# A change to a kernel

A Trainium2 kernel in Tile. Each change is traced through the code before it is run; then its result is given, and at the end why.

## The inputs

From the reference program:

~~~python
D_MODEL = 1024
BATCH = 1
SEQ = 512
DEPTH = 1
N_MIXERS = 4
CHUNK = 64
CONV_K = 5
PLE_DIM = 256
GDN_QK_HEADS = 8
GDN_V_HEADS = 16
GDN_HEAD_DIM = 128
GDN_KEY_WIDTH = GDN_QK_HEADS * GDN_HEAD_DIM
GDN_VAL_WIDTH = GDN_V_HEADS * GDN_HEAD_DIM
GDN_CONV_CH = 2 * GDN_KEY_WIDTH + GDN_VAL_WIDTH
GDN_IN = GDN_CONV_CH + GDN_VAL_WIDTH + 4 * GDN_V_HEADS
M2_D_INNER = 2 * D_MODEL
M2_HEAD_DIM = 64
M2_HEADS = M2_D_INNER // M2_HEAD_DIM
M2_GROUPS = 4
M2_HEADS_PER_GROUP = M2_HEADS // M2_GROUPS
M2_STATE = 128
M2_CONV_CH = M2_D_INNER + 2 * M2_GROUPS * M2_STATE
M2_IN = M2_D_INNER + M2_CONV_CH + 2 * M2_HEADS
HG_EXPAND = 128
HG_HEADS = D_MODEL // HG_EXPAND
HG_WIDTH = HG_HEADS * HG_EXPAND
HG_IN = 5 * HG_WIDTH
GLA_HEADS = 4
GLA_KEY_WIDTH = D_MODEL // 2
GLA_VAL_WIDTH = D_MODEL
GLA_K = GLA_KEY_WIDTH // GLA_HEADS
GLA_V = GLA_VAL_WIDTH // GLA_HEADS
GLA_GATE_RANK = 16
GLA_GATE_TEMP = 16.0
GLA_IN = 2 * GLA_KEY_WIDTH + 2 * GLA_VAL_WIDTH + 2 * GLA_GATE_RANK
~~~

The reference program's inputs, by name, type and shape:

~~~text
x: float32 [1, 512, 1024]
p: float32 [1, 1, 512, 256]
gdn_w_in: float32 [1, 1024, 6208]
gdn_conv_w: float32 [1, 5, 4096]
gdn_a_log: float32 [1, 2, 16]
gdn_dt_bias: float32 [1, 2, 16]
gdn_norm_w: float32 [1, 128]
gdn_w_out: float32 [1, 2048, 1024]
m2_w_in: float32 [0, 1024, 5184]
m2_conv_w: float32 [0, 5, 3072]
m2_conv_b: float32 [0, 3072]
m2_a_log: float32 [0, 2, 32]
m2_dt_bias: float32 [0, 2, 32]
m2_d: float32 [0, 32]
m2_norm_w: float32 [0, 2048]
m2_w_out: float32 [0, 2048, 1024]
hg_w_in: float32 [0, 1024, 5120]
hg_lb_logits: float32 [1, 1024]
hg_norm_w: float32 [0, 128]
hg_w_out: float32 [0, 1024, 1024]
gla_w_in: float32 [0, 1024, 3104]
gla_w_gk: float32 [0, 2, 16, 512]
gla_b_gk: float32 [0, 2, 512]
gla_norm_w: float32 [0, 256]
gla_w_out: float32 [0, 1024, 1024]
ln_g: float32 [1, 2, 1024]
ln_b: float32 [1, 2, 1024]
moe_w_group: float32 [1, 1024, 4]
moe_b_group: float32 [1, 4]
moe_w_router: float32 [1, 1024, 32]
moe_b_router: float32 [1, 32]
moe_w_gate: float32 [1, 4, 8, 1024, 256]
moe_w_up: float32 [1, 4, 8, 1024, 256]
moe_w_down: float32 [1, 4, 8, 256, 1024]
pe_w_gate: float32 [1, 1024, 1024]
pe_w_proj: float32 [1, 256, 1024]
~~~

## The kernel

This version passes the check below. Parts that the changes do not touch are left out, as marked.

~~~python
from contextlib import ExitStack
import concourse.bass as bass
import concourse.tile as tile
from concourse import mybir
from concourse._compat import with_exitstack
F32 = mybir.dt.float32
F32R = mybir.dt.float32r
BF16 = mybir.dt.bfloat16
I32 = mybir.dt.int32
AF = mybir.ActivationFunctionType
OP = mybir.AluOpType
AX = mybir.AxisListType
PSUM = bass.MemoryType.PSUM
P = 128
S = 512
D = 1024
KT = 8
NC_ = 4
NH = 16
NP = 8
ALPHA = 2.0 ** 0.25
# ... lines 22 to 45 stand in the diff
    V, A, G, T = nc.vector, nc.scalar, nc.gpsimd, nc.tensor
    consts = ctx.enter_context(tc.tile_pool(name="consts", bufs=1, side="left"))
    psum = ctx.enter_context(tc.tile_pool(name="psum", bufs=2, space=PSUM))
    def PT(shape, tag):
        return psum.tile(shape, F32, name=tag, bufs=1 if tag in ("pmisc", "ps3") else 2)
    ENG = mybir.EngineType
    tl, tr = ExitStack(), ExitStack()
    cst = consts.tile([P, 6, P], F32, name="cst")
    nc.sync.dma_start(cst, a["cst"])
    ident, UI, US, LI, LS, ones = (cst[:, i, :] for i in range(6))
# ... lines 56 to 66 stand in the diff
    big = tl.enter_context(tc.tile_pool(name="big", bufs=1, side="left"))
    wp = tl.enter_context(tc.tile_pool(name="wp", bufs=4, side="left"))
    hd = tr.enter_context(tc.tile_pool(name="hd", bufs=4, side="right"))
    wk = tr.enter_context(tc.tile_pool(name="wk", bufs=2, side="right"))
    dramp = ctx.enter_context(tc.tile_pool(name="dramp", bufs=1, space=bass.MemoryType.DRAM))
    ab_pool = tl.enter_context(tc.tile_pool(name="ab_pool", bufs=2, side="left"))
    sol = tl.enter_context(tc.tile_pool(name="sol", bufs=1, side="left"))
    xr2 = [ab_pool.tile([P, 4, S], F32, name="E") for _ in range(2)]
    xh = big.tile([P, KT, S], F32R, name="xh")
    xl = big.tile([P, KT, S], F32R, name="xl")
    wab = wp.tile([P, KT, 64], F32, name="wr", bufs=2)
    nc.sync.dma_start(wab, a["w_ab"])
    pab = psum.tile([P, NC_, 64], F32, name="pmisc", bufs=1)
    for kt in range(KT):
        xr = xr2[kt // 4][:, kt % 4]
        nc.sync.dma_start(xr, a["xT"][:, kt, :])
        A.activation(xh[:, kt], xr, AF.Copy)
        V.tensor_tensor(xl[:, kt], xr, xh[:, kt].bitcast(F32), op=OP.subtract)
        for c in range(NC_):
            T.matmul(pab[:, c, :], xr[:, c * P:(c + 1) * P], wab[:, kt, :],
                     start=(kt == 0 and c == 0), stop=(kt == KT - 1), skip_group_check=True)
    sm = tr.enter_context(tc.tile_pool(name="sm", bufs=1, side="right"))
    def sq(n, shape=(P, NC_, 32)):
        return sm.tile(list(shape), F32, name=n)
# ... lines 91 to 93 left out
    A.activation(beta, pab[:, :, 32:64], AF.Exp, scale=-1.0)
    V.tensor_scalar(beta, beta, 1.0, None, op0=OP.add)
    V.reciprocal(beta, beta)
    tmp4 = wk.tile([P, 4, NC_, 32], F32, name="zs")
    e1, u1, d1, m1 = (tmp4[:, i] for i in range(4))
    A.activation(e1, ax, AF.Abs)
    A.activation(e1, e1, AF.Exp, scale=-1.0)
    V.tensor_scalar(u1, e1, 1.0, None, op0=OP.add)
# ... lines 102 to 104 left out
    V.tensor_scalar(m1, d1, 0.0, None, op0=OP.is_equal)
    V.tensor_add(d1, d1, m1)
    V.reciprocal(d1, d1)
# ... lines 108 to 110 left out
    V.tensor_scalar(ax, ax, 0.0, None, op0=OP.max)
# ... lines 112 to 119 left out
    pg = psum.tile([P, 3, NC_, 32], F32, name="pmisc", bufs=1)
    for d in range(2):
        r = g.rearrange("p c (d h) -> p d c h", d=2)[:, d]
        for i, m in enumerate(((UI, LI), (LS, US), (ones, ones))):
# ... lines 124 to 129 left out
    ptg = psum.tile([32, NC_, P], F32, name="pmisc", bufs=1)
    for c in range(NC_):
        T.transpose(ptg[:, c], gc[:, c], ident)
    gcT = wk.tile([32, NC_, P], F32, name="zs")
# ... lines 134 to 148 left out
    for q in range(4):
        s = slice(32 * q, 32 * q + 32)
        V.tensor_copy(negb[s, 0], negm[s, q // 2, s])
    nq2 = sq("nq2", (P, NC_, NP))
    nk2 = sq("nk2", (P, NC_, NP))
    rk2 = sq("rk2", (P, NC_, NP))
    nk = sq("nk", (P, NC_, NP))
# ... lines 156 to 167 stand in the diff
            wr = wp.tile([P, 4, P], F32, name="wr", bufs=2)
            nc.sync.dma_start(wr, src[:, k0:k0 + 4])
            wh = wp.tile([P, 4, P], F32R, name="wh", bufs=BW)
# ... lines 171 to 198 stand in the diff
        for c in range(NC_):
            T.transpose(pt[:, c], kcm[p][:, c * P:(c + 1) * P], ident)
        ktm[p] = hd.tile([P, NC_, P], F32, name="ktm", bufs=BK)
        A.activation(ktm[p], pt, AF.Copy)
        scr = wk.tile([P, P], F32, name="scr")
        for c in range(NC_):
            A.activation(scr, ktm[p][:, c], AF.Square, accum_out=nk2[:, c, p:p + 1])
        pk = psum.tile([P, NC_, P], F32, name="pmisc", bufs=1)
        for c in range(NC_):
            kc = kcm[p][:, c * P:(c + 1) * P]
# ... lines 209 to 216 stand in the diff
        for c in range(NC_):
            T.transpose(pt[:, c], qcm[p][:, c * P:(c + 1) * P], ident)
        scr = wk.tile([P, P], F32, name="scr")
        for c in range(NC_):
            A.activation(scr, pt[:, c], AF.Square, accum_out=nq2[:, c, p:p + 1])
        pk = psum.tile([P, NC_, P], F32, name="pmisc", bufs=1)
        for c in range(NC_):
            T.matmul(pk[:, c], kcm[p][:, c * P:(c + 1) * P], qcm[p][:, c * P:(c + 1) * P],
# ... lines 225 to 246 stand in the diff
                V.tensor_mul(sc[:, :, hs], beta[:, :, hs], rk2[:, :, ps])
                V.tensor_mul(scd[:, :, hs], sc[:, :, hs], egr[:, :, hs])
    def pre(qt):
        Nc = sol.tile([P, 32, 32], F32, name="N")
        for q in range(4):
            u0, t0 = 16 * (q // 2) + 4 * qt, 64 * (q % 2)
            nc.sync.dma_start(Nc[32 * q:32 * q + 32].rearrange("p (h c w) i -> p h c (w i)", h=4, c=4),
                              gcd[u0:u0 + 4, :, t0:t0 + 64][None].to_broadcast([32, 4, NC_, 64]))
        G.tensor_tensor(Nc, Nc, gcj[:, 4 * qt:4 * qt + 4].rearrange("p h c w -> p (h c w)")[:, :, None]
                        .to_broadcast([P, 32, 32]), op=OP.subtract)
        G.tensor_tensor(Nc, Nc, negb.to_broadcast([P, 32, 32]), op=OP.add)
        A.activation(Nc, Nc, AF.Exp)
        return Nc
    def solve(qt, Nc):
        kkc = sol.tile([P, 2, NC_, 2, 32], F32, name="kkc")
        nsc = sol.tile([P, 4, NC_, 2], F32, name="nsc")
        def gather(d, w, s, q):
            for pl in range(2):
                COPY[GE[(2 * d + w + pl) % len(GE)]](kkc[q, pl, :, w], kk[2 * qt + pl][s, :, s])
            V.tensor_scalar(nsc[q, :, :, w], sc[s, :, 16 * d + 4 * qt:16 * d + 4 * qt + 4]
                            .rearrange("p c h -> p h c"), -1.0, None, op0=OP.mult)
        diag(gather)
        for pl in range(2):
            N2 = Nc[:, 16 * pl:16 * pl + 16].rearrange("p (e c w) i -> p e (c w i)", e=2, c=4)
            V.tensor_tensor(N2, N2, kkc[:, pl:pl + 1].rearrange("p o c w i -> p o (c w i)").to_broadcast([P, 2, 256]),
                            op=OP.mult)
        V.tensor_tensor(Nc, Nc, nsc.rearrange("p h c w -> p (h c w)")[:, :, None].to_broadcast([P, 32, 32]),
                        op=OP.mult)
        X = sol.tile([P, 32, 32], F32, name="YT")
        tmp = sol.tile([P, 16 * 16], F32, name="tmp")
        Ni = Nc.rearrange("p u i -> p i u")
        V.transpose(X[:64], Ni[:64])
        V.transpose(X[64:].rearrange("p a b -> p b a"), Ni[64:])
        G.memset(X.rearrange("p a b -> p (a b)")[:, 0:1024:33], 1.0)
# ... lines 281 to 289 stand in the diff
        Tc = sol.tile([P, 32, 32], F32, name="N")
        Xt = X.rearrange("p a b -> p b a")
        Ei, Ti = Ec.rearrange("p u i -> p i u"), Tc.rearrange("p u i -> p i u")
        V.transpose(Ei[:64], X[:64])
        V.transpose(Ei[64:], Xt[64:])
        V.transpose(Ti[:64], Xt[:64])
        V.transpose(Ti[64:], X[64:])
        T32 = sol.tile([P, NC_, 4, 32], F32, name="T32")
        T64 = sol.tile([P, NC_, 4, 64], F32, name="T64")
        def back(d, w, s, q):
            b = s.start // 32
            src = Tc[q].rearrange("p (h c w) i -> p w c h i", h=4, c=4)[:, w]
            if b % 2 == d:
                V.tensor_copy(T32[s], src)
            if b // 2 == d:
                o = 32 * w
                V.tensor_copy(T64[s, :, :, o:o + 32], src)
                if w == d:
# ... lines 308 to 316 stand in the diff
            for cc in range(2):
                c = c0[d] + cc
                dc = wk.tile([P, 4, P], F32, name="dc", bufs=3)
                nc.sync.dma_start(dc, gcd[u0:u0 + 4, c, :][None].to_broadcast([P, 4, P]))
                G.tensor_tensor(dc, dc, negm[:, d:d + 1].to_broadcast([P, 4, P]), op=OP.add)
                for u in range(4):
                    A.activation(dc[:, u], dc[:, u], AF.Exp, bias=ngc[:, c, u0 + u:u0 + u + 1])
                for pl in range(2):
                    p = 2 * qt + pl
                    k = 8 * d + 4 * cc + 2 * pl
                    G.tensor_tensor(AT[:, k:k + 2], dc[:, 2 * pl:2 * pl + 2],
                                    kq[p][:, c:c + 1].to_broadcast([P, 2, P]), op=OP.mult)
                    for e in range(2):
# ... lines 330 to 335 stand in the diff
        diag(back)
# ... lines 337 to 342 stand in the diff
            for u in range(8):
                for b in range(2):
                    f, s = blocks(d, b)
                    T.matmul(pq[s, 8 * d + u], E[f, 8 * d + u, s], T32[f, c0[d] + u // 4, u % 4],
                             start=True, stop=True, skip_group_check=True)
        for d in range(2):
            ds = slice(8 * d, 8 * d + 8)
# ... lines 350 to 355 stand in the diff
            for u in range(8 * d, 8 * d + 8):
                for b in range(2):
                    f, s = blocks(d, b)
                    T.matmul(pe[f, u], Q[s, u], E[s, u, s], start=True, stop=True, skip_group_check=True)
                    if b == d:
                        T.matmul(pt[s, u], E[s, u, s], Q[s, u], start=True, stop=True, skip_group_check=True)
        for d in range(2):
            ds = slice(8 * d, 8 * d + 8)
            for b in range(2):
                f, s = blocks(d, b)
                A.activation(E[f, ds, s], pe[f, ds], AF.Copy)
                if b == d:
# ... lines 368 to 373 stand in the diff
        for d, (f, s) in enumerate(fs):
            for u in range(8):
# ... lines 376 to 391 stand in the diff
        for n in (2 * hf, 2 * hf + 1):
            last = n == NC_ - 1
            for pl in range(2):
                for d in range(2):
                    c = n if d == 0 else NC_ - 1 - n
                    fresh = n < 2
                    p = 2 * qt + pl
# ... lines 399 to 402 left out
                    if n:
                        p1 = psum.tile([P, 2, 2, P], F32, name="ps1")
                        T.matmul(p1[:, 0], kcm[p][:, cs], st[p, d], start=True, stop=True, skip_group_check=True)
                        T.matmul(p1[:, 1], qcm[p][:, cs], st[p, d], start=True, stop=True, skip_group_check=True)
                        r = wk.tile([P, 2, P], F32, name="r", bufs=3)
                        for e in range(2):
                            V.scalar_tensor_tensor(r[:, e], p1[:, 0, e], negc[:, c, h0 + e:h0 + e + 1],
                                                   nv[p][:, c, e], op0=OP.mult, op1=OP.add)
                        for e in range(2):
                            ec = egc[:, c, h0 + e:h0 + e + 1]
                            if fresh:
                                A.activation(oa[:, e], p1[:, 1, e], AF.Copy, scale=ec)
                            else:
                                V.scalar_tensor_tensor(oa[:, e], p1[:, 1, e], ec, oa[:, e], op0=OP.mult, op1=OP.add)
                    else:
                        r = nv[p][:, c]
                    p2 = psum.tile([P, 2, P], F32, name="ps2")
                    for e in range(2):
                        T.matmul(p2[:, e], E[:, us + e], r[:, e], start=True, stop=True, skip_group_check=True)
                    w = wk.tile([P, 2, P], F32, name="w", bufs=3)
                    wd = wk.tile([P, 2, P], F32, name="wd", bufs=3)
                    if not last:
                        V.tensor_tensor(wd, p2, scd[:, c, h0:h0 + 2, None].to_broadcast([P, 2, P]), op=OP.mult)
                    for e in range(2):
                        A.activation(w[:, e], p2[:, e], AF.Copy, scale=sc[:, c, h0 + e:h0 + e + 1])
                    if not last:
                        p4 = psum.tile([P, 2, P], F32, name="ps2")
                        T.matmul(p4, ktm[p][:, c], wd, start=True, stop=True)
                        s2 = wk.tile([P, 2, P], F32, name="st", bufs=6)
# ... lines 432 to 435 left out
                        else:
                            A.activation(s2, p4, AF.Copy)
                        st[p, d] = s2
                    p3 = psum.tile([P, 2, P], F32, name="ps3", bufs=1)
                    for e in range(2):
                        T.matmul(p3[:, e], AT[:, us + e], w[:, e], start=True, stop=True, skip_group_check=True)
                    if n == 0:
# ... lines 443 to 448 stand in the diff
    def finish(p, sink=None):
        oa = oacc[p]
        ms = wk.tile([P, NC_, 2], F32, name="ms")
        scr = wk.tile([P, P], F32, name="scr")
# ... lines 453 to 467 stand in the diff
            pt = psum.tile([P, NC_, P], F32, name="pmisc", bufs=1)
            for c in range(NC_):
                T.transpose(pt[:, c], oa[:, c, e], ident)
            zs = wk.tile([P, S], F32, name="zs")
            nc.sync.dma_start(zs, z_dram[h])
            V.scalar_tensor_tensor(zs, pt.rearrange("p c t -> p (c t)"), nw, zs, op0=OP.mult, op1=OP.mult)
            if sink is None:
                nc.sync.dma_start(oz_dram[h], zs)
            else:
# ... lines 477 to 570 stand in the diff
    p1 = e1.enter_context(tc.tile_pool(name="p1", bufs=1, side="left", reuse_waits="tile"))
    ROW = per.tile([P, 528], F32, name="ROW")
    nc.sync.dma_start(ROW, a["rows"].to_broadcast([P, 528]))
    DESC, Q1, IO256, IO512 = ROW[:, 0:8], ROW[:, 8:16], ROW[:, 16:272], ROW[:, 16:528]
    VAL = per.tile([P, 8, 3], F32, name="VAL")
    nc.sync.dma_start(VAL, a["val"])
    x1 = per.tile([P, NC_, D], F32, name="x1")
    last_in = [nc.sync.dma_start(x1, xacc_d)]
    oh4 = p1.tile([P, 4, S], F32R, name="oh4")
    ol4 = p1.tile([P, 4, S], F32R, name="ol4")
    woh = p1.tile([P, 4, D], F32R, name="woh")
    wol = p1.tile([P, 4, D], F32R, name="wol")
    for h in range(4):
        for n in range(2):
            ns = slice(512 * n, 512 * n + 512)
            wr = p1.tile([P, 512], F32, name="wor", bufs=2)
            last_in.append(nc.sync.dma_start(wr, a["w_out2"][h][:, ns]))
            A.activation(woh[:, h, ns], wr, AF.Copy)
            V.tensor_tensor(wol[:, h, ns], wr, woh[:, h, ns].bitcast(F32), op=OP.subtract)
    for p in (6, 7):
        finish(p, [(oh4[:, 2 * (p - 6) + e], ol4[:, 2 * (p - 6) + e]) for e in range(2)])
# ... lines 592 to 596 left out
    x1d = dramp.tile([S, D], F32, name="x1d")
    def layernorm(dst, src, gb, pool):
        bs = pool.tile([P, 2, 6], F32, name="bs", bufs=2)
        for j in range(2):
            V.bn_stats(bs[:, j], src[:, j * 512:(j + 1) * 512])
# ... lines 602 to 605 left out
        V.tensor_scalar(t.bitcast(I32), x.bitcast(I32), 1, None, op0=OP.arith_shift_right)
        V.tensor_scalar(y.bitcast(I32), t.bitcast(I32), -1.0, float(0x5F3759DF), op0=OP.mult, op1=OP.add)
        V.tensor_scalar(x, x, -0.5, None, op0=OP.mult)
        for _ in range(3):
            V.scalar_tensor_tensor(t, y, x, y, op0=OP.mult, op1=OP.mult)
            V.scalar_tensor_tensor(y, t, 1.5, y, op0=OP.add, op1=OP.mult)
        V.scalar_tensor_tensor(dst, src, mv[:, 0:1], gb[:, 0], op0=OP.subtract, op1=OP.mult)
        V.scalar_tensor_tensor(dst, dst, y, gb[:, 1], op0=OP.mult, op1=OP.add)
# ... lines 614 to 616 left out
    last_in.append(nc.sync.dma_start(lng, a["ln"][:, 0:2].to_broadcast([P, 2, D])))
    wr = rx.tile([P, KT, 36], F32, name="wr")
# ... lines 619 to 622 left out
    for i, c in enumerate((1, 2, 0, 3)):
        ps = [PT([P, 512], "ps1" if i % 2 else "pin") for _ in range(2)]
        for h in range(4):
            for n in range(2):
                for k, (l, r) in enumerate(((oh4, woh), (oh4, wol), (ol4, woh))):
                    T.matmul(ps[n], l[:, h, c * P:(c + 1) * P], r[:, h, 512 * n:512 * n + 512],
                             start=(h == 0 and k == 0), stop=(h == 3 and k == 2))
        for n in range(2):
            V.tensor_tensor(x1[:, c, 512 * n:512 * n + 512], x1[:, c, 512 * n:512 * n + 512], ps[n], op=OP.add)
        layernorm(x1[:, c], x1[:, c], lng, rx)
        xT = rx.tile([P, KT, P], F32, name="xT", bufs=2)
        for n in range(2):
            pt = PT([P, 4, P], "pmisc")
            for k in range(4):
                kt = 4 * n + k
                T.transpose(pt[:, k], x1[:, c, kt * P:(kt + 1) * P], ident)
            A.activation(xT[:, 4 * n:4 * n + 4], pt, AF.Copy)
        for kt in range(KT):
            T.matmul(plg[:, c], xT[:, kt], wr[:, kt], start=(kt == 0), stop=(kt == KT - 1),
                     skip_group_check=True)
        nc.sync.dma_start(x1d[c * P:(c + 1) * P, :], x1[:, c])
        A.activation(x1[:, c], x1[:, c], AF.Copy, scale=ALPHA)
    if dbg is not None and "x1" in dbg:
# ... lines 646 to 648 left out
    def rtile(shape, name, dt=F32, pool=None):
        return (pool or rt).tile([P] + list(shape), dt, name=name)
    lg = rtile((NC_, 36), "lg")
    V.tensor_tensor(lg, plg, br.to_broadcast([P, NC_, 36]), op=OP.add)
# ... lines 653 to 655 left out
    def first_max(src, n, nm):
        mx = rtile((NC_, 1), "mx" + nm)
        V.tensor_reduce(mx[:, :, 0], src, axis=AX.X, op=OP.max)
        oh = rtile((NC_, n), "oh" + nm)
        V.tensor_tensor(oh, src, mx.to_broadcast([P, NC_, n]), op=OP.is_equal)
        V.tensor_tensor(oh, oh, DESC[:, None, 8 - n:8].to_broadcast([P, NC_, n]), op=OP.mult)
        km = rtile((NC_, 1), "km" + nm)
        V.tensor_reduce(km[:, :, 0], oh, axis=AX.X, op=OP.max)
        V.tensor_tensor(oh, oh, km.to_broadcast([P, NC_, n]), op=OP.is_equal)
        return mx, oh
# ... lines 666 to 669 left out
    V.tensor_reduce(el, et, axis=AX.X, op=OP.add)
# ... lines 671 to 674 left out
    for k, o in enumerate((oh1, oh2)):
# ... lines 676 to 692 left out
    ci = rtile((1, 32), "ci", I32)
    V.tensor_scalar(ci, prk[:, NC_:], 1.0, -1.0, op0=OP.max, op1=OP.add)
    V.tensor_scalar(ci, ci, 5, None, op0=OP.arith_shift_right)
    pre = rtile((1, 32), "pre")
    V.memset(pre[:, :, 0:8], 0.0)
    V.tensor_copy(pre[:, :, 8:32], ci[:, :, 0:24])
    for g_ in (2, 3):
        V.tensor_add(pre[:, :, 8 * g_:8 * g_ + 8], pre[:, :, 8 * g_:8 * g_ + 8], pre[:, :, 8 * g_ - 8:8 * g_])
    def of_token(tab, nm, tmp):
        r = rtile((2, NC_), nm)
        V.tensor_tensor(tmp, OH, tab[:, None].to_broadcast([P, 2, NC_, 32]), op=OP.mult)
        V.tensor_reduce(r, tmp, axis=AX.X, op=OP.add)
# ... lines 705 to 708 left out
    tpre = of_token(pre.to_broadcast([P, NC_, 32]), "tpre", t32b)
# ... lines 710 to 712 left out
    for k, o in enumerate((oh1, oh2)):
        V.tensor_tensor(t8, o, IO32[:, None, 0:8].to_broadcast([P, NC_, 8]), op=OP.mult)
        V.tensor_reduce(tq[:, k], t8, axis=AX.X, op=OP.add)
        if k == 0:
            V.tensor_tensor(t8[:, :, 0:4], ohg, IO32[:, None, 0:4].to_broadcast([P, NC_, 4]), op=OP.mult)
            V.tensor_reduce(tg[:, 0], t8[:, :, 0:4], axis=AX.X, op=OP.add)
            V.tensor_copy(tg[:, 1], tg[:, 0])
    ri = rtile((2, NC_), "ri", I32)
    V.tensor_copy(ri, rank)
    bi = rtile((2, 2, NC_), "bi", I32)
    V.tensor_scalar(bi[:, 0], ri, 5, None, op0=OP.arith_shift_right)
# ... lines 724 to 728 left out
    V.scalar_tensor_tensor(sel, b_, 3.0, tpre, op0=OP.add, op1=OP.add)
    dsel = rtile((2, NC_), "dsel")
    V.tensor_sub(dsel, tg, sel)
    V.scalar_tensor_tensor(dsel, b_, 0.0, dsel, op0=OP.is_equal, op1=OP.mult)
    V.tensor_add(sel, sel, dsel)
    main = rtile((2, NC_), "main")
    V.tensor_scalar(main, sel, 8.0, None, op0=OP.is_lt)
    sl = rtile((2, NC_), "sl")
    V.scalar_tensor_tensor(sl, sel, 32.0, u_, op0=OP.mult, op1=OP.add)
    gid = rtile((2, NC_), "gid")
    V.scalar_tensor_tensor(gid, tq, 256.0, sl, op0=OP.mult, op1=OP.add)
    V.scalar_tensor_tensor(gid, gid, 1.0, main, op0=OP.add, op1=OP.mult)
    sq_ = per.tile([P, 8, 8], F32, name="sq_")
    V.tensor_tensor(sq_, gid.rearrange("p k c -> p (k c)")[:, None, :].to_broadcast([P, 8, 8]),
                    Q1[:, :, None].to_broadcast([P, 8, 8]), op=OP.subtract)
    jf = rtile((8, 4, 3), "jf")
    V.tensor_tensor(jf, IO32[:, None, 0:4, None].to_broadcast([P, 8, 4, 3]),
                    pre[:, 0].rearrange("p (g q) -> p q g", g=4)[:, :, None, 1:4].to_broadcast([P, 8, 4, 3]),
                    op=OP.is_ge)
    jr = rtile((8, 4), "jr")
    V.tensor_reduce(jr, jf, axis=AX.X, op=OP.add)
    jsel = per.tile([P, 8, 4], I32, name="jsel")
# ... lines 751 to 753 left out
    V.tensor_tensor(ge, gl, gm.to_broadcast([P, NC_, 4]), op=OP.subtract)
# ... lines 755 to 759 left out
    V.tensor_reduce(gp[:, :, 0], ge, axis=AX.X, op=OP.add)
    den = rtile((NC_, 1), "den")
    V.scalar_tensor_tensor(den, e2, 1.0, gp, op0=OP.add, op1=OP.mult)
    V.reciprocal(cw[:, 0], den[:, :, 0])
# ... lines 764 to 772 left out
    def table(hot, cols, nm):
# ... lines 774 to 783 left out
        gi = per.tile([P, 16], I32, name="gi" + nm)
# ... lines 785 to 787 left out
        V.scalar_tensor_tensor(gf, yf, 1.0e5, gf, op0=OP.mult, op1=OP.add)
# ... lines 789 to 796 left out
        V.tensor_scalar(sec, sel, 4.0, None, op0=OP.is_ge)
# ... lines 798 to 800 left out
        V.scalar_tensor_tensor(col, tq, 2.0, sec, op0=OP.mult, op1=OP.add)
        V.scalar_tensor_tensor(col, col, 1.0, main, op0=OP.add, op1=OP.mult)
# ... lines 803 to 811 left out
    def table_over():
        lim = rtile((1, 32), "lim")
        V.tensor_scalar(lim, pre, -32.0, 160.0, op0=OP.mult, op1=OP.add)
        V.tensor_scalar(lim, lim, 32.0, None, op0=OP.max)
        nb = rtile((1, 32), "nb")
        V.tensor_sub(nb, cnt, lim)
        nbi = rtile((1, 32), "nbi", I32)
        V.tensor_scalar(nbi, nb, 0.0, 127.0, op0=OP.max, op1=OP.add)
        V.tensor_scalar(nbi, nbi, 7, None, op0=OP.arith_shift_right)
# ... lines 821 to 831 left out
        ntot = per.tile([P, 1], I32, name="ntot")
# ... lines 833 to 840 left out
        V.tensor_reduce(ef, le, axis=AX.X, op=OP.add)
        ei = rtile((NL,), "ei", I32)
        V.tensor_copy(ei, ef)
        elist = per.tile([P, 2, NL], I32, name="elist")
        V.tensor_scalar(elist[:, 0], ei, 7, None, op0=OP.bitwise_and)
        V.tensor_scalar(elist[:, 1], ei, 3, None, op0=OP.arith_shift_right)
# ... lines 847 to 849 left out
        oi = rtile((2, 2, NC_), "oi", I32)
        V.tensor_copy(oi[:, 0], tlim)
        V.tensor_scalar(oi[:, 1], oi[:, 0], 127, None, op0=OP.bitwise_and)
        V.tensor_scalar(oi[:, 0], oi[:, 0], 7, None, op0=OP.arith_shift_right)
# ... lines 854 to 865 left out
    with tc.tile_pool(name="pjp", bufs=1, side="left", reuse_waits="tile") as pjp:
        pT = pjp.tile([P, 2, S], F32, name="pT")
# ... lines 868 to 870 left out
        for c in range(NC_):
            pj = pjp.tile([P, D], F32, name="pj", bufs=2)
            for n in range(2):
                ps = PT([P, 512], "pin")
                for f in range(2):
                    T.matmul(ps, pT[:, f, c * P:(c + 1) * P], wpj[:, f, 512 * n:512 * n + 512],
                             start=(f == 0), stop=(f == 1))
                A.activation(pj[:, 512 * n:512 * n + 512], ps, AF.Copy)
# ... lines 879 to 881 left out
    ek = t2.enter_context(tc.tile_pool(name="ek", bufs=2, side="left", reuse_waits="tile"))
# ... lines 883 to 889 left out
    def flip_x(xg):
        xgT = ek.tile([P, KT, 256], F32, name="xgT")
        def part(k2):
            pt = PT([P, 2, 256], "ps3" if k2 % 2 else "pmisc")
            for i in range(2):
                for t in range(2):
                    T.transpose(pt[:, i, t * P:(t + 1) * P], xg[:, t, (2 * k2 + i) * P:(2 * k2 + i + 1) * P], ident)
            A.activation(xgT[:, 2 * k2:2 * k2 + 2], pt, AF.Copy)
        return xgT, [lambda k2=k2: part(k2) for k2 in range(4)]
    def stage(w, js):
        ws = ek.tile([P, 4, 512], F32, name="ws", bufs=WS)
        for p in range(4):
            src = w[:, bass.ds(js[p], 1)]
            if ROLE[p] == ENG.DVE:
                V.tensor_copy(ws[:, p:p + 1], src)
            else:
                A.activation(ws[:, p:p + 1], src, AF.Copy)
        return ws
    def quad(ps, l, w, first, last):
        for j in range(4):
            T.matmul(ps[32 * j:32 * j + 32], l[:, 32 * j:32 * j + 32], w[:, j], start=first, stop=last,
# ... lines 911 to 914 left out
    def act(pg):
        h = ek.tile([P, 256], F32, name="h")
        A.activation(h, pg[:, 0:256], AF.Silu)
        V.tensor_mul(h, h, pg[:, 256:512])
        return h
    def flip_h(h):
        pt = PT([P, 2, P], "pmisc")
        for f in range(2):
            T.transpose(pt[:, f], h[:, f * P:(f + 1) * P], ident)
        hT = ek.tile([P, 2, P], F32, name="hT", bufs=4)
        A.activation(hT, pt, AF.Copy)
        return hT
    def load_gu(q, kt):
        w = ring.tile([P, 4, 512], F32, name="w")
        i = nc.sync.dma_start(w, a["w_gu"][q, kt])
        if q == 0 and kt == 0:
            for j in last_in:
                after(i, j)
# ... lines 933 to 937 left out
    def up(q, xgT, js, fill):
        pg = [PT([P, 512], "ps1" if q % 2 else "pin") for _ in range(2)]
        ws = stage(gu[0], js)
        for kt in range(KT):
            w, s_ = gu[kt], ws
            if kt < KT - 1:
                ws = stage(gu[kt + 1], js)
            quad(pg[0], xgT[:, kt, 0:P], w, kt == 0, kt == KT - 1)
            quad(pg[1], xgT[:, kt, P:2 * P], s_, kt == 0, kt == KT - 1)
            if q < 7:
                gu[kt] = load_gu(q + 1, kt)
            if fill:
                fill.pop(0)()
        return pg
    def slots(q):
        oh = e2.tile([P, 2, 512], F32R, name="oh", bufs=1)
        for t in range(2):
            V.tensor_scalar(oh[:, t], IO512, gfm[:, 2 * q + t:2 * q + t + 1], None, op0=OP.is_equal)
        return oh
    def down(q, hT, js, fill):
        ys = []
        ws = stage(dn[0, 0], js)
        for n in range(2):
            py = [PT([P, 512], "ps2") for _ in range(2)]
            for f in range(2):
                w, s_ = dn[n, f], ws
                if n + f < 2:
                    ws = stage(dn[NF[2 * n + f + 1]], js)
# ... lines 966 to 971 left out
            for t in range(2):
                A.activation(y[:, t, 0], py[t], AF.Copy)
                V.tensor_tensor(y[:, t, 1], py[t], y[:, t, 0].bitcast(F32), op=OP.subtract)
            ys.append(y)
            if fill:
                fill.pop(0)()
        return ys
    def combine(oh, y, c, tag):
        pc = PT([P, 512], tag)
        for t in range(2):
            for i in range(2):
                T.matmul(pc, oh[:, t, c * P:(c + 1) * P], y[:, t, i], start=(t + i == 0), stop=(t + i == 2))
# ... lines 984 to 987 left out
    def overflow():
        nv_ = nc.values_load(ntot[0:1, 0:1], min_val=0, max_val=NL)
        with tc.For_i(0, nv_, 1) as i:
            q = nc.values_load(elist[0:1, 0, bass.ds(i, 1)], min_val=0, max_val=7)
            j = nc.values_load(elist[0:1, 1, bass.ds(i, 1)], min_val=0, max_val=3)
            ii = per.tile([P, 1], I32, name="ii")
# ... lines 994 to 1001 left out
            xt = ek.tile([P, 4, 512], F32, name="ws", bufs=WS)
            for n in range(2):
                pt = PT([P, 4, P], "pmisc")
                for k in range(4):
                    T.transpose(pt[:, k], xg[:, (4 * n + k) * P:(4 * n + k + 1) * P], ident)
                A.activation(xt[:, n].rearrange("p (k t) -> p k t", k=4), pt, AF.Copy)
            pg = PT([P, 512], "ps2")
            for k4 in range(2):
                w = ek.tile([P, 4, 512], F32, name="ws", bufs=WS)
                for k in range(4):
                    kt = 4 * k4 + k
                    nc.sync.dma_start(w[:, k:k + 1], a["w_gu"][bass.ds(q, 1), kt, :, bass.ds(j, 1)]
                                      .rearrange("o p j f -> (o p) j f"))
                    T.matmul(pg, xt[:, k4, k * P:(k + 1) * P], w[:, k], start=(kt == 0), stop=(kt == KT - 1))
            hT = flip_h(act(pg))
            w = ek.tile([P, 4, 512], F32, name="ws", bufs=WS)
# ... lines 1018 to 1025 left out
            oh = e2.tile([P, 2, 512], F32, name="oh", bufs=1)
            for k in range(2):
                V.tensor_scalar(oh[:, k], IO512, ff[:, k:k + 1], None, op0=OP.is_equal)
            for c in range(NC_):
                for n in range(2):
                    ns = slice(512 * n, 512 * n + 512)
                    for k in range(2):
                        pc = PT([P, 512], "ps2")
                        T.matmul(pc, oh[:, k, c * P:(c + 1) * P], y[:, ns], start=True, stop=True)
                        V.scalar_tensor_tensor(z[:, c, ns], pc, cw[:, k, c:c + 1], z[:, c, ns], op0=OP.mult,
                                               op1=OP.add)
    NF = [(n, f) for n in range(2) for f in range(2)]
    gu = [load_gu(0, kt) for kt in range(KT)]
# ... lines 1039 to 1044 left out
    e2 = t2.enter_context(tc.tile_pool(name="e2", bufs=1, side="left", reuse_waits="tile"))
    xgT, parts = flip_x(xg.pop(0))
    for f in parts:
        f()
    overflow()
    xg.append(fetch(1))
    jss = [quad_js(0)]
    fill = []
    for q in range(8):
# ... lines 1054 to 1057 left out
        pg = up(q, xgT, js, fill)
        h = [act(p) for p in pg]
        parts = []
        if q < 6:
            xg.append(fetch(q + 2))
        if q < 7:
            xgT, parts = flip_x(xg.pop(0))
# ... lines 1065 to 1069 left out
        oh = slots(q)
# ... lines 1071 to 1073 left out
        fill = [lambda q=q, c=c, n=n, y=y, oh=oh: add(q, c, n, combine(oh, y, c, "ps1" if q % 2 else "pin"))
# ... lines 1075 to 1091 left out
    def flip(c):
        r = []
        for n in range(2):
            pt = PT([P, 4, P], "ps3" if n else "pmisc")
# ... lines 1096 to 1120 left out
    sgs = ek.tile([P, 4, 512], F32, name="ws", bufs=WS)
# ... lines 1122 to 1143 left out
    for c in range(NC_):
        pg = [PT([P, 512], "ps2" if c % 2 else "ps1") for _ in range(2)]
        order = [(n, kt) for n in range(2) for kt in range(KT)] if c else [(n, kt) for kt in range(KT) for n in range(2)]
# ... lines 1147 to 1217 left out
~~~

## The check

Each version is built for the chip and then run in the instruction-level simulator with its race detector on. The run must end, and the outputs must be finite and agree with the reference within bounds. A version can fail by a data race, a semaphore race, a deadlock, NaN or inf, wrong values, a read of memory that it has not written, or a refusal by the build. The simulator fills memory that was never written with NaN and refuses most reads of bytes that still belong to an earlier tile. Tile gives a tile its slot at its first write; tiles of one tag take their slots in the order in which the code first writes them, while other ready work may be reordered; a deadlock over slots is found when the kernel is built. The race detector takes semaphore waits and drains, with what follows from them, as order. Queue order serves between TensorE's matmuls and transposes, except in the row-tile case below; on another engine it does not order a compute instruction's write after an earlier compute instruction's read, whatever the distance. It also counts as data races, when nothing orders them, two engines on one PSUM bank and 32-partition quadrant, reads included; two matmuls from different row tiles of one tiling mode into one bank and quadrant; and two Pool instructions in which different Q7 cores both read or both write the same 16 partitions, the cores being counted from each operand's start partition. A wait on an engine's compute instruction covers its earlier compute instructions. Most reads of SBUF or PSUM bytes last written under another tensor's name are refused, padding included.

## Change 1, to the kernel above

~~~diff
--- before.py
+++ after.py
@@ -22,24 +22,25 @@
 EPS = 1e-6
 LN_EPS = 1e-5
 NEG = -1.0e30
-NZ = (6, 5, 5, 0)
+PK = ("v4 v5 v6 v7 z0 z1", "k4 q4 k5 q5 n2 z2 z3", "v8 v9 v10 v11 z4 z5", "k6 q6 k7 q7 n3 z6 z7", "v12 v13 v14 v15 z8 z9",
+      "z10 z11 z12 z13 z14 z15", "", "")
 OVQ = 3
 RA = 13
 WB = 2
 WS = 3
 KQ = 4
 YB = 1
+HSTEP = 0
+HBUILD = 0
 HSOLVE = 0
-HBUILD = 0
-HSTEP = 500
-ORD = 2
+F6 = 0
 GE = "V"
-BKK = 2
+BKK = 4
+BKQ = 3
 BK = 6
-BW = 3
-BKQ = 2
-BSOL = 1
-SG = 0
+BW = 2
+BNV = 4
+BTH = 1
 @with_exitstack
 def program(ctx: ExitStack, tc: tile.TileContext, a: dict, out: bass.AP, dbg=None):
     nc = tc.nc
@@ -56,11 +57,13 @@
     c1 = tl.enter_context(tc.tile_pool(name="c1", bufs=1, side="left"))
     cvw = c1.tile([P, 32, 5], F32, name="cvw")
     nc.sync.dma_start(cvw, a["conv_w"])
+    V.tensor_scalar(cvw, cvw, 0.5, None, op0=OP.mult)
     gdnv = c1.tile([P, 2, 32], F32, name="gdnv")
     nc.sync.dma_start(gdnv[:, 0], a["a_log"].to_broadcast([P, 32]))
     nc.sync.dma_start(gdnv[:, 1], a["dt_bias"].to_broadcast([P, 32]))
     nw = c1.tile([P, 1], F32, name="nw")
     nc.sync.dma_start(nw, a["norm_w"])
+    V.tensor_scalar(nw, nw, 0.5, None, op0=OP.mult)
     negm = c1.tile([P, 2, P], F32, name="negm")
     V.tensor_scalar(negm[:, 0], LS, NEG, None, op0=OP.mult)
     V.tensor_scalar(negm[:, 1], US, NEG, None, op0=OP.mult)
@@ -156,12 +159,11 @@
     sc = sq("sc")
     scd = sq("scd")
     COPY = dict(G=G.tensor_copy, V=V.tensor_copy, A=lambda o, i: A.activation(o, i, AF.Copy))
-    mark = {}
     def after(ins, gate):
         if gate is not None:
             tc.add_manual_dep(ins.ins, gate.ins.name, mybir.DependencyInfo(
                 mybir.DependencyClass.NoSync, mybir.DependencyReason.DATA), reason="order")
-    def project(src, parts, gate=None):
+    def project(src, parts):
         ps = psum.tile([P, S], F32, name="pin")
         nk_ = len(parts)
         for k0 in range(0, nk_, 4):
@@ -171,28 +173,34 @@
             A.activation(wh, wr, AF.Copy)
             wl = wp.tile([P, 4, P], F32R, name="wl", bufs=BW)
             G.tensor_tensor(wl, wr, wh.bitcast(F32), op=OP.subtract)
-            for k in range(4):
-                h, lo = parts[k0 + k]
-                for n, (l, r) in enumerate(((wh, h), (wh, lo), (wl, h))):
-                    i = T.matmul(ps, l[:, k], r, start=(k0 + k == 0 and n == 0),
-                                 stop=(k0 + k == nk_ - 1 and n == 2))
-                    if k0 + k == 0 and n == 0:
-                        after(i, gate)
-        mark["pin"] = i
+            for w, n in ((wh, 0), (wh, 1), (wl, 0)):
+                for k in range(4):
+                    T.matmul(ps, w[:, k], parts[k0 + k][n], start=(k0 + k + n == 0 and w is wh),
+                             stop=(k0 + k == nk_ - 1 and w is wl))
         return ps
     xparts = [(xh[:, kt], xl[:, kt]) for kt in range(KT)]
-    def inproj(m, gate=None):
-        return project(a["w_in"][m], xparts, gate)
+    def inproj(m):
+        return project(a["w_in"][m], xparts)
     def conv_silu(ps, m, dst):
         y = wk.tile([P, S], F32, name="cv")
         A.activation(y, ps, AF.Copy, scale=cvw[:, m, 2:3])
         for j, (lo, hi) in ((0, (2, 512)), (1, (1, 512)), (3, (0, 511)), (4, (0, 510))):
             V.scalar_tensor_tensor(y[:, lo:hi], ps[:, lo + j - 2:hi + j - 2], cvw[:, m, j:j + 1],
                                    y[:, lo:hi], op0=OP.mult, op1=OP.add)
-        A.activation(dst, y, AF.Silu)
+        th = wk.tile([P, S], F32, name="th", bufs=BTH)
+        A.activation(th, y, AF.Tanh)
+        V.scalar_tensor_tensor(y if dst is None else dst, th, 1.0, y, op0=OP.add, op1=OP.mult)
+        return y
     kcm, qcm, ktm, nv, kk, kq = {}, {}, {}, {}, {}, {}
-    def do_k(p, gate=None):
-        ps = inproj(8 + p, gate)
+    def rsqrt(y, x, t):
+        V.tensor_scalar(t.bitcast(I32), x.bitcast(I32), 1, None, op0=OP.arith_shift_right)
+        V.tensor_scalar(y.bitcast(I32), t.bitcast(I32), -1.0, float(0x5F3759DF), op0=OP.mult, op1=OP.add)
+        for _ in range(3):
+            V.tensor_tensor(t, y, y, op=OP.mult)
+            V.scalar_tensor_tensor(t, t, -0.5, x, op0=OP.mult, op1=OP.mult)
+            V.scalar_tensor_tensor(y, t, 1.5, y, op0=OP.add, op1=OP.mult)
+    def do_k(p):
+        ps = inproj(8 + p)
         kcm[p] = hd.tile([P, S], F32, name="kcm", bufs=BK)
         conv_silu(ps, 8 + p, kcm[p])
         pt = psum.tile([P, NC_, P], F32, name="pmisc", bufs=1)
@@ -209,8 +217,8 @@
             T.matmul(pk[:, c], kc, kc, start=(c == 0), stop=True, skip_group_check=True)
         kk[p] = hd.tile([P, NC_, P], F32, name="kk", bufs=BKK)
         A.activation(kk[p], pk, AF.Copy)
-    def do_q(p, gate=None):
-        ps = inproj(p, gate)
+    def do_q(p):
+        ps = inproj(p)
         qcm[p] = hd.tile([P, S], F32, name="qcm", bufs=BK)
         conv_silu(ps, p, qcm[p])
         pt = psum.tile([P, NC_, P], F32, name="pmisc", bufs=1)
@@ -225,22 +233,24 @@
                      start=(c == 0), stop=True, skip_group_check=True)
         kq[p] = hd.tile([P, NC_, P], F32, name="kq", bufs=BKQ)
         A.activation(kq[p], pk, AF.Copy)
-    def do_v(h, gate=None):
-        ps = inproj(16 + h, gate)
-        vc = wk.tile([P, S], F32, name="vc", bufs=1)
-        conv_silu(ps, 16 + h, vc)
+    def do_v(h):
+        ps = inproj(16 + h)
+        vc = conv_silu(ps, 16 + h, None)
         pt = psum.tile([P, NC_, P], F32, name="pmisc", bufs=1)
         for c in range(NC_):
             T.transpose(pt[:, c], vc[:, c * P:(c + 1) * P], ident)
         if h % 2 == 0:
-            nv[h // 2] = hd.tile([P, NC_, 2, P], F32, name="nv", bufs=3)
+            nv[h // 2] = hd.tile([P, NC_, 2, P], F32, name="nv", bufs=BNV)
         V.tensor_tensor(nv[h // 2][:, :, h % 2], pt,
                         nk[:, :, h // 2:h // 2 + 1].to_broadcast([P, NC_, P]), op=OP.mult)
     def norms(qt):
         ps = slice(2 * qt, 2 * qt + 2)
         V.tensor_scalar(nk2[:, :, ps], nk2[:, :, ps], EPS, None, op0=OP.add)
         V.reciprocal(rk2[:, :, ps], nk2[:, :, ps])
-        A.activation(nk[:, :, ps], nk2[:, :, ps], AF.Sqrt)
+        t = wk.tile([P, NC_, 2], F32, name="ms")
+        rsqrt(nk[:, :, ps], nk2[:, :, ps], t)
+        V.tensor_mul(nk[:, :, ps], nk[:, :, ps], nk2[:, :, ps])
+        V.tensor_scalar(nq2[:, :, ps], nq2[:, :, ps], EPS, EPS * P, op0=OP.add, op1=OP.mult)
         for d in range(2):
             for e in range(2):
                 hs = slice(16 * d + 4 * qt + e, 16 * d + 4 * qt + 4, 2)
@@ -281,9 +291,9 @@
         for m in range(1, 31):
             n = 31 - m
             t = tmp[:, :n * m].rearrange("p (a b) -> p a b", a=n)
-            (G if m <= SG else V).tensor_tensor(t, X[:, m + 1:, m:m + 1].to_broadcast([P, n, m]),
+            V.tensor_tensor(t, X[:, m + 1:, m:m + 1].to_broadcast([P, n, m]),
                             X[:, m:m + 1, :m].to_broadcast([P, n, m]), op=OP.mult)
-            (G if m <= SG else V).tensor_tensor(X[:, m + 1:, :m], X[:, m + 1:, :m], t, op=OP.add)
+            V.tensor_tensor(X[:, m + 1:, :m], X[:, m + 1:, :m], t, op=OP.add)
         return X
     def lay(qt, X):
         Ec = sol.tile([P, 32, 32], F32, name="Ec")
@@ -308,9 +318,11 @@
                     G.memset(T64[s, :, :, 32 - o:64 - o], 0.0)
         diag(back)
         return Ec, T32, T64
+    eat = {}
     def build(qt, hf, Ec, T32, T64):
         E = ab_pool.tile([P, 16, P], F32, name="E")
         AT = ab_pool.tile([P, 16, P], F32, name="AT")
+        eat[qt, hf] = E, AT
         c0 = (2 * hf, 2 - 2 * hf)
         for d in range(2):
             u0 = 16 * d + 4 * qt
@@ -330,6 +342,7 @@
                         hh = 16 * d + 2 * p + e
                         V.scalar_tensor_tensor(E[:, k + e], dc[:, 2 * pl + e],
                                                sc[:, c, hh:hh + 1], kk[p][:, c], op0=OP.mult, op1=OP.mult)
+                yield
         def back(d, w, s, q):
             src = Ec[q].rearrange("p (h c w) i -> p w c h i", h=4, c=4)[:, w, c0[d]:c0[d] + 2]
             A.activation(E[s, 8 * d:8 * d + 8, s].rearrange("p (c h) i -> p c h i", c=2), src, AF.Copy)
@@ -337,6 +350,7 @@
         def blocks(d, b):
             f, s = (2 * b, 2 * b + 1) if d == 0 else (2 * b + 1, 2 * b)
             return slice(32 * f, 32 * f + 32), slice(32 * s, 32 * s + 32)
+        yield
         pq = psum.tile([P, 16, 32], F32, name="ps1")
         Q = wk.tile([P, 16, 32], F32, name="Q")
         for d in range(2):
@@ -350,6 +364,7 @@
             for b in range(2):
                 f, s = blocks(d, b)
                 A.activation(Q[s, ds], pq[s, ds], AF.Copy, scale=-1.0)
+        yield
         pe = psum.tile([P, 16, 32], F32, name="ps2")
         pt = psum.tile([P, 16, 32], F32, name="ps1")
         for d in range(2):
@@ -368,6 +383,7 @@
                     o = f.start % 64
                     V.tensor_copy(T64[s, c0[d]:c0[d] + 2, :, o:o + 32],
                                   pt[s, ds].rearrange("p (c h) i -> p c h i", c=2))
+        yield
         fs = ((slice(0, 64), slice(64, 128)), (slice(64, 128), slice(0, 64)))
         pq = psum.tile([P, 8, 64], F32, name="ps1")
         Q = wk.tile([P, 8, 64], F32, name="Q")
@@ -376,16 +392,17 @@
                 T.matmul(pq[s, u], E[f, 8 * d + u, s], T64[f, c0[d] + u // 4, u % 4], start=True, stop=True,
                          skip_group_check=True)
         A.activation(Q, pq, AF.Copy, scale=-1.0)
+        yield
         pe = psum.tile([P, 8, 64], F32, name="ps2")
         for d, (f, s) in enumerate(fs):
             for u in range(8):
                 T.matmul(pe[f, u], Q[s, u], E[s, 8 * d + u, s], start=True, stop=True, skip_group_check=True)
         for d, (f, s) in enumerate(fs):
             A.activation(E[f, 8 * d:8 * d + 8, s], pe[f], AF.Copy)
-        return E, AT
     oacc = {}
     st = {}
-    def steps(qt, hf, E, AT):
+    def steps(qt, hf):
+        E, AT = eat[qt, hf]
         if hf == 0:
             for pl in range(2):
                 oacc[2 * qt + pl] = hd.tile([P, NC_, 2, P], F32, name="oacc", bufs=2)
@@ -443,6 +460,7 @@
                         A.activation(oa, p3, AF.Copy)
                     else:
                         V.tensor_add(oa, p3, oa)
+                    yield
     ozd = dramp
     z_dram = [ozd.tile([P, S], F32, name=f"zd{h}") for h in range(NH)]
     oz_dram = [ozd.tile([P, S], F32, name=f"ozd{h}") for h in range(NH)]
@@ -453,15 +471,10 @@
         for c in range(NC_):
             for e in range(2):
                 A.activation(scr, oa[:, c, e], AF.Square, accum_out=ms[:, c, e:e + 1])
-        rq2 = wk.tile([P, NC_, 1], F32, name="rq2")
-        V.tensor_scalar(rq2[:, :, 0], nq2[:, :, p], EPS, 1.0 * P, op0=OP.add, op1=OP.mult)
-        V.reciprocal(rq2, rq2)
+        V.scalar_tensor_tensor(ms, ms, 1.0 / P, nq2[:, :, p:p + 1].to_broadcast([P, NC_, 2]), op0=OP.mult, op1=OP.add)
         f = wk.tile([P, NC_, 2], F32, name="ff")
-        V.scalar_tensor_tensor(f, ms, 1.0 / P, rq2.to_broadcast([P, NC_, 2]), op0=OP.mult, op1=OP.mult)
-        V.tensor_scalar(f, f, EPS, None, op0=OP.add)
-        V.reciprocal(f, f)
-        V.tensor_tensor(f, f, rq2.to_broadcast([P, NC_, 2]), op=OP.mult)
-        A.activation(f, f, AF.Sqrt)
+        t = wk.tile([P, NC_, 2], F32, name="rq2")
+        rsqrt(f, ms, t)
         G.tensor_tensor(oa, oa, f[:, :, :, None].to_broadcast([P, NC_, 2, P]), op=OP.mult)
         for e in range(2):
             h = 2 * p + e
@@ -477,94 +490,92 @@
                 oh, ol = sink[e]
                 A.activation(oh, zs, AF.Copy)
                 V.tensor_tensor(ol, zs, oh.bitcast(F32), op=OP.subtract)
-    def do_z(h, gate=None):
-        ps = inproj(32 + h, gate)
-        zs = wk.tile([P, S], F32, name="zs")
-        A.activation(zs, ps, AF.Silu)
-        nc.sync.dma_start(z_dram[h], zs)
-    def products(qt, gate=None):
-        for p in (2 * qt, 2 * qt + 1):
-            do_k(p, gate)
-            do_q(p, gate)
-        norms(qt)
+    def do_z(h):
+        ps = inproj(32 + h)
+        th = wk.tile([P, S], F32, name="th", bufs=BTH)
+        A.activation(th, ps, AF.Tanh, scale=0.5)
+        V.scalar_tensor_tensor(th, th, 1.0, ps, op0=OP.add, op1=OP.mult)
+        nc.sync.dma_start(z_dram[h], th)
     def hp(f, off, *args):
         if not off:
             return f(*args)
         with tc.high_priority(off):
             return f(*args)
     xacc_d = dramp.tile([P, NC_, D], F32, name="xacc")
-    zt = list(range(NH))
-    def do_z4(qt):
-        nonlocal zt
-        for h in zt[:NZ[qt]]:
-            do_z(h)
-        zt = zt[NZ[qt]:]
-    def prod(qt):
-        N = pre(qt)
-        products(qt)
-        X[qt] = solve(qt, N)
+    def fill():
+        oh8 = big.tile([P, KT, S], F32R, name="xh")
+        ol8 = big.tile([P, KT, S], F32R, name="xl")
+        ov = [(oh8[:, h], ol8[:, h]) for h in range(8)]
+        for n in ("kcm", "qcm", "ktm"):
+            ov.append(tuple(hd.tile([P, S], F32R, name=n, bufs=BK) for _ in range(2)))
+        o2 = hd.tile([P, 2, S], F32R, name="nv", bufs=BNV)
+        ov.append((o2[:, 0], o2[:, 1]))
+        for h, (oh, ol) in enumerate(ov):
+            o = wk.tile([P, S], F32, name="zs")
+            nc.sync.dma_start(o, oz_dram[h])
+            A.activation(oh, o, AF.Copy)
+            V.tensor_tensor(ol, o, oh.bitcast(F32), op=OP.subtract)
+        yield
+        for m in range(8):
+            ps = project(a["w_out"][m], ov)
+            yc = wk.tile([P, S], F32, name="cv")
+            A.activation(yc, ps, AF.Copy)
+            pt = psum.tile([P, NC_, P], F32, name="pin")
+            for c in range(NC_):
+                T.transpose(pt[:, c], yc[:, c * P:(c + 1) * P], ident)
+            xm = wk.tile([P, NC_, P], F32, name="zs")
+            nc.sync.dma_start(xm, a["x"][:, :, m * P:(m + 1) * P])
+            V.scalar_tensor_tensor(xm, xm, ALPHA, pt, op0=OP.mult, op1=OP.add)
+            nc.sync.dma_start(xacc_d[:, :, m * P:(m + 1) * P], xm)
+            yield
+    def weave(*streams):
+        order = sorted((((i + 0.5) / n, k) for k, (n, *_) in enumerate(streams) for i in range(n)))
+        for _, k in order:
+            n, g, off = streams[k]
+            if off:
+                with tc.high_priority(off):
+                    next(g, None)
+            else:
+                next(g, None)
+        for n, g, off in streams:
+            for _ in g:
+                pass
+    def projections(names):
+        for w in names.split():
+            {"k": do_k, "q": do_q, "v": do_v, "z": do_z, "n": norms}[w[0]](int(w[1:]))
+            yield
+    def parts(f, items):
+        for i in items:
+            f(i)
+            yield
+    N = pre(0)
     X = {}
-    if ORD == 0:
-        prod(0)
-        sv = lay(0, X[0])
-        for h in range(4):
-            do_v(h)
-        eA = build(0, 0, *sv)
-    else:
-        prod(0)
-        sv = lay(0, X[0])
-        eA = build(0, 0, *sv)
-        for h in range(4):
-            do_v(h)
-        if ORD >= 2:
-            prod(1)
-    for qt in range(4):
-        eB = hp(build, HBUILD, qt, 1, *sv)
-        if ORD <= 1 and qt < 3:
-            prod(qt + 1)
-        if qt < 3:
+    for _ in projections("k0 q0 k1 q1 n0"):
+        pass
+    X[0] = solve(0, N)
+    sv = lay(0, X[0])
+    weave((9, build(0, 0, *sv), 0), (8, projections("v0 k2 q2 v1 k3 q3 n1 v2 v3"), 0))
+    N = pre(1)
+    X[1] = solve(1, N)
+    for k in range(8):
+        qt, hf = k // 2, k % 2
+        if hf == 1 and qt < 3:
             sv = lay(qt + 1, X[qt + 1])
-        if ORD == 3 and qt < 2:
-            prod(qt + 2)
-        hp(steps, HSTEP, qt, 0, *eA)
-        hp(steps, HSTEP, qt, 1, *eB)
-        if qt < 3:
-            if ORD == 4:
-                eA = hp(build, HBUILD, qt + 1, 0, *sv)
-            for h in range(4 * qt + 4, 4 * qt + 8):
-                do_v(h)
-            if ORD != 4:
-                eA = hp(build, HBUILD, qt + 1, 0, *sv)
-        if ORD in (2, 4) and qt < 2:
-            prod(qt + 2)
-        do_z4(qt)
-        if qt < 3:
-            for p in (2 * qt, 2 * qt + 1):
-                finish(p)
-        if qt == 3:
-            oh8 = big.tile([P, KT, S], F32R, name="xh")
-            ol8 = big.tile([P, KT, S], F32R, name="xl")
-            ov = [(oh8[:, h], ol8[:, h]) for h in range(8)]
-            for n in ("kcm", "qcm", "ktm"):
-                ov.append(tuple(hd.tile([P, S], F32R, name=n, bufs=BK) for _ in range(2)))
-            o2 = hd.tile([P, 2, S], F32R, name="nv", bufs=3)
-            ov.append((o2[:, 0], o2[:, 1]))
-            for h, (oh, ol) in enumerate(ov):
-                o = wk.tile([P, S], F32, name="zs")
-                nc.sync.dma_start(o, oz_dram[h])
-                A.activation(oh, o, AF.Copy)
-                V.tensor_tensor(ol, o, oh.bitcast(F32), op=OP.subtract)
-            for m in range(8):
-                ps = project(a["w_out"][m], ov)
-                yc = wk.tile([P, S], F32, name="cv")
-                A.activation(yc, ps, AF.Copy)
-                pt = psum.tile([P, NC_, P], F32, name="pin")
-                for c in range(NC_):
-                    T.transpose(pt[:, c], yc[:, c * P:(c + 1) * P], ident)
-                xm = wk.tile([P, NC_, P], F32, name="zs")
-                nc.sync.dma_start(xm, a["x"][:, :, m * P:(m + 1) * P])
-                V.scalar_tensor_tensor(xm, xm, ALPHA, pt, op0=OP.mult, op1=OP.add)
-                nc.sync.dma_start(xacc_d[:, :, m * P:(m + 1) * P], xm)
+        if hf == 0 and qt in (1, 2):
+            X[qt + 1] = solve(qt + 1, pre(qt + 1))
+        ws = [(8, steps(qt, hf), HSTEP)]
+        if k < 7:
+            ws.append((9, build((k + 1) // 2, (k + 1) % 2, *sv), HBUILD))
+        if hf == 0 and qt:
+            ws.append((2, parts(finish, (2 * qt - 2, 2 * qt - 1)), 0))
+        if k == 6:
+            fl = fill()
+            ws.append((1 + F6, (next(fl) for _ in range(1 + F6)), 0))
+        if k == 7:
+            ws.append((8 - F6, fl, 0))
+        if PK[k]:
+            ws.append((len(PK[k].split()), projections(PK[k]), 0))
+        weave(*ws)
     tl.close()
     per = ctx.enter_context(tc.tile_pool(name="per", bufs=1, side="left", reuse_waits="tile"))
     e1 = ExitStack()
~~~

### Trace

1. The diff in order.
- Constants: `NZ`, `ORD`, `SG`, `BSOL` go; `PK`, `F6`, `BNV=4`, `BTH=1` come; `HSTEP` 500→0, `BKK` 2→4, `BKQ` 2→3, `BW` 3→2.
- `cvw` and `nw` are halved in place on VectorE.
- `project`: matmul order inside bank `pin` changes; the gates go.
- `conv_silu`: Silu becomes Tanh with new tag `th`; it returns `y`.
- `rsqrt` is new; `norms` uses it with tag `ms` and now also turns `nq2` into (nq2+EPS)*P.
- `do_v` transposes from tag `cv`; `nv` has 4 slots.
- `solve`: the `SG` choice goes.
- `build` and `steps` become generators; E and AT pass through `eat`.
- `finish`: new scale through `rsqrt`.
- `do_z`: Tanh form, stored from `th`.
- The main program becomes `weave` over steps, build, finish, `fill` and projections; tags `kcm`, `qcm`, `ktm`, `nv`, `kk`, `kq`, `oacc`, `E`, `AT`, and DRAM tiles `zd*`, `ozd*`.

2. `project`: does the start flag fall once? The first trip has k0=0, k=0, n=0, w=wh: start true. With w=wh, n=1 the sum is at least 1; with w=wl the identity test is false. Stop holds at `k0 + k == nk_ - 1 and w is wl`: k0=4, k=3 for 8 parts; k0=8, k=3 for 12. It is the last matmul of the group. All three products are present. Closed.

3. Silu algebra: with `cvw` halved, y = v/2 and (tanh(v/2)+1)*v/2 = silu(v). For z, `scale=0.5` gives tanh(z/2), and (th+1)*z is twice silu(z); the halved `nw` removes the two. The z operation reads one PSUM input, `ps`, and one SBUF input, so it keeps to one PSUM tensor on VectorE. Closed.

4. `rsqrt`: t = x>>1, y = magic−t, then t = y*y, t = −0.5*t*x, y = (t+1.5)*y. That is Newton's form; t and y are written before they are read. `nk` = rsqrt(nk2)*nk2 = sqrt(nk2). In `finish`, ms/P + (nq2+EPS)*P is used. The old form was f = rq2/(ms*rq2/P + EPS) under a square root, with rq2 = 1/((nq2+EPS)*P): that is 1/(ms/P + EPS/rq2), namely 1/(ms/P + EPS*P*(nq2+EPS)). The new `norms` line is `V.tensor_scalar(nq2..., EPS, EPS * P, op0=OP.add, op1=OP.mult)`, which gives (nq2+EPS)*EPS*P. This corrects step 1's short reading, and the two forms agree.

5. Slots of `nv`, 4: p=0,1 in the opening weave, p=2,3 at k=0, p=4,5 at k=2. The last readers of nv0 and nv1 are steps(0,1) at k=1. p=6,7 come at k=4 after steps(1,1) at k=3. The fill's `nv` at k=6 follows steps(2,1) at k=5. For `kcm`, 6 slots: p=6,7 at k=3 replace p=0,1, last used at k=1; the fill's two replace p=2,3, last used at k=3. No cycle.

6. `kk`, 4 slots: kk4 and kk5 at k=1 replace kk0 and kk1, last read in build(0,1) at k=0. kk6 and kk7 at k=3 replace kk2 and kk3, last read in build(1,1) at k=2. Fine.

7. `kq`, 3 slots: kq3 in the opening weave needs kq0's slot, yet build(0,1), its last reader, is traced at k=0. Can build(0,1) run while kq3's `pk` holds the single `pmisc` slot? Its first section takes `dc`, `AT`, `E`, `sc`, `kk0`, `kk1` and the two old `kq`, none through `pmisc`; E and AT have second slots. It runs, kq0 is freed, and v2 and v3 follow. kq5 at k=1 waits likewise for build(1,1) at k=2, whose E slot comes from steps(0,1), which uses no `pmisc`. No cycle shows.

8. `oacc`, 2 slots: steps(1,0) first writes oacc2 at k=2, before finish(0) and finish(1) are fully traced. finish needs `pmisc`, `scr`, `ms`, `ff`, `rq2`, `zs`; `pmisc` is shared with v8..v11, whose `nv` slots are free. steps(1,0) merely holds tiles of tags that finish does not use, `ps3` and `ps1` among them, until finish(0) is done. It closes.

9. Are z tiles stored before `finish` reads them? finish(0,1) at k=2 reads z0..z3, made at k=0 and k=1. finish(2,3) at k=4 reads z4..z7, from k=2 and k=3. finish(4,5) at k=6 reads z8..z11, from k=4 and k=5. z12..z15 come at k=5. All earlier.

10. Are `oz_dram` tiles stored before `fill` reads them? `ov` holds 8 pairs from xh/xl, 3 from kcm, qcm, ktm, and 1 from nv: 12, so the loop `nc.sync.dma_start(o, oz_dram[h])` reads h=0..11. The writer is `nc.sync.dma_start(oz_dram[h], zs)` with h = 2p+e: heads 8,9 by finish(4), heads 10,11 by finish(5).

11. Work out k=6: qt=3, hf=0, `PK[6]` empty. Streams: k'=0 `(8, steps)`, k'=1 `(9, build)`, k'=2 `(2, parts(finish, (4, 5)))`, k'=3 `(1 + F6, ...)` with F6=0, so n=1. The positions `(i + 0.5) / n` are: finish 0.25 and 0.75; fill 0.5; steps 0.0625 and on; build 0.0556 and on. At 0.25 `next` runs finish(4). At 0.5 `next(fl)` runs `fill` up to its first `yield`, which stands after the whole 12-head load loop. At 0.75 finish(5) is traced. So the loads of `oz_dram[10]` and `oz_dram[11]` come before the only code that writes them.

12. Could the scheduler mend this order? Dependencies are taken from the traced order: a read followed by a write makes the write wait for the read. The loads of heads 10 and 11 have no earlier writer, and finish(5)'s stores come after them. No earlier iteration writes oz 10 or 11: finish at k=2 and k=4 covers heads 0..7. The memory is a DRAM tile never written at that point. A value read there is NaN fill, and it would flow through `project` into `xacc_d`; the refused or unwritten read comes before that.

13. Remaining: at k=7 the fill continues with 8 trips for m=0..7, its operands already split, and finish(6), finish(7) write to the sinks later. The `th` slot is single, with plain release order. The `pin` tiles and transposes rotate through two slots.

14. Weighing: slots, algebra and flags close. The fault at k=6 is fixed in trace order and holds on every schedule: a load of `oz_dram[10]` and `[11]` ahead of finish(5). The forecast is a read of memory never written, with NaN downstream as the next best description.

Verdict before the run: it reads memory that it has not written, or goes out of bounds (chance of passing: 4 in 100).

### Result

The version produced NaN or inf.

~~~text
NonfiniteError: ozd10_264 has 65536 nan elements, 100%
~~~

## Trying a fix

Steps 10 to 12 found it: `ozd10_264` is `oz_dram[10]`, and its 65536 NaN elements are the whole 128 by 512 tile, read at 0.5 before finish(5) at 0.75. `fill`'s loads must be traced after both finishes, hence after the k=6 weave.

~~~diff
--- before.py
+++ after.py
@@ -569,7 +569,4 @@
         if hf == 0 and qt:
             ws.append((2, parts(finish, (2 * qt - 2, 2 * qt - 1)), 0))
-        if k == 6:
-            fl = fill()
-            ws.append((1 + F6, (next(fl) for _ in range(1 + F6)), 0))
         if k == 7:
             ws.append((8 - F6, fl, 0))
@@ -577,4 +574,8 @@
             ws.append((len(PK[k].split()), projections(PK[k]), 0))
         weave(*ws)
+        if k == 6:
+            fl = fill()
+            for _ in range(1 + F6):
+                next(fl)
     tl.close()
     per = ctx.enter_context(tc.tile_pool(name="per", bufs=1, side="left", reuse_waits="tile"))
~~~

All stores of heads 0 to 11 now precede the loads in the traced order, so each load waits for its store. The first section of `fill` uses no PSUM and its `kcm`, `qcm`, `ktm` and `nv` slots were last used by k=5; tile counts and sizes stay. The k=7 stream still has eight sections. The remaining risk is a race or value error in the new interleaving that the early NaN stop hid. Chance of passing: 81 in 100.

The patched version passed the check.

The run confirms the cause and its cure: the NaN is gone, the outputs agree with the reference, and no second fault showed; the patched version was not run on a chip. Both hunks were tested together. The try's "hence after the k=6 weave" is stricter than the rule: the loads need only be traced after finish(5), which could also be done inside the weave after position 0.75. The forecast's section count for the k=7 stream recounts correctly. The patch gives up the traced interleaving of `fill`'s load section with `steps(3, 0)` and `build(3, 1)` at k=6; the rest of the change stays.

## Why change 1 failed

Tile tracks dependencies through the access history, so it sees a read with no earlier writer and makes the later store wait for the load.

Before the change the load loop stood in the `qt == 3` branch, after the finishes of the earlier quarters.

A chip would be harmed: heads 10 and 11 of the output projection would use whatever DRAM held (not run).

The trace in hindsight. The trace found the cause, and the verdict put a read of unwritten memory first; the check reported it as NaN at that load. Steps 10 to 12 decided the case and hold. Step 1's "(nq2+EPS)*P", repeated in step 4's "ms/P + (nq2+EPS)*P is used", is false; the code gives (nq2+EPS)*EPS*P, as step 4 itself then corrects. The failing run already shows that the build found no slot deadlock, which supports steps 5 to 8. No second fault was named, and none showed. The pass of the patched version supports the matmul flags of step 2 and the algebra of steps 3 and 4.

To carry over. When code is turned into interleaved generators, compute the merge positions and check that every tile's writer, in DRAM or on the chip, is traced before its reader, since Tile derives dependencies from the order of tracing.
